# A change to a kernel

A Trainium2 kernel in Tile. Each change is traced through the code before it is run; then its result is given, and at the end why.

## The inputs

From the reference program:

~~~python
D_MODEL = 2048
BATCH = 1
SEQ = 256
DEPTH = 1
PLE_DIM = 256
N_HEADS = 16
HEAD_DIM = 128
D_ATTN = N_HEADS * HEAD_DIM
D_RNN = ((4 * D_MODEL // 3 + 255) // 256) * 256
N_RNN_BLOCKS = 16
RNN_BLOCK = D_RNN // N_RNN_BLOCKS
CONV_WIDTH = 4
LRU_C = 8.0
D_FF = ((8 * D_MODEL + 3 * 256 - 1) // (3 * 256)) * 256
Q_BLOCK = 128
EPS = 1e-6
IN_WIDTHS = (D_RNN, D_RNN, D_ATTN, D_ATTN, D_ATTN, D_MODEL, D_MODEL)
D_IN = sum(IN_WIDTHS)
IN_SPLIT_POINTS = tuple(int(v) for v in np.cumsum(IN_WIDTHS)[:-1])
DEPTH_2 = 2
D_MIX = D_MODEL
A_HEADS = 4
A_HEAD_DIM = 128
A_QK_HALF = A_HEAD_DIM // 2
D_A = A_HEADS * A_HEAD_DIM
B_HEADS = 8
B_HEAD_DIM = 128
D_B = B_HEADS * B_HEAD_DIM
DILATED_PATTERNS = ((128, 1), (512, 4), (2048, 16))
D_C = D_MIX - D_A - D_B
CONV_WIDTH_2 = 31
BLOCK = 128
N_BUCKETS = 32
MAX_DISTANCE = 2048
N_ATTN_HEADS = A_HEADS + B_HEADS
ALPHA = (2 * DEPTH_2) ** 0.25
BETA = (8 * DEPTH_2) ** -0.25
EPS_2 = 1e-5
D_IN_2 = sum(IN_SIZES)
def setup_inputs(seed=0):
    out = dict(first_inputs(seed))
    for name, value in second_inputs(seed + 1).items():
        if name != "x":
            out[name + "_2"] = value
    return out
def setup_inputs(seed=0):
    import zlib
    import numpy as np
    out = dict(_drawn_inputs(seed))
    spreads = {}
    factors = {'g_mix': 5.259,
     'b_rg_a': 8.0,
     'b_rg_x': 8.0,
     'q_gain': 8.0,
     'k_gain': 8.0,
     'g_ffn': 4.262,
     'g_ple': 27.907,
     'diff_lambda_2': 6.755,
     'diff_head_gain_2': 43.367,
     'conv_b_2': 8.0,
     'conv_ln_g_2': 41.856,
     'conv_ln_b_2': 38.124}
    for name, (base, spread) in spreads.items():
        noise = np.random.default_rng([zlib.crc32(name.encode()), seed]).standard_normal(out[name].shape)
        drawn = base * np.exp(spread * noise) if base else spread * noise
        out[name] = __import__('jax').numpy.asarray(drawn.astype(out[name].dtype))
    for name, factor in factors.items():
        out[name] = (out[name] * factor).astype(out[name].dtype)
    return out
~~~

## The kernel

This version passes the check below. Parts that the changes do not touch are left out, as marked.

~~~python
import math
from collections import deque
from contextlib import ExitStack
import numpy as np
import concourse.bass as bass
from concourse import mybir
from concourse._compat import with_exitstack
F32 = mybir.dt.float32
F32R = mybir.dt.float32r
AF = mybir.ActivationFunctionType
OP = mybir.AluOpType
AX = mybir.AxisListType
T = 256
D = 2048
KD = D // 128
D_RNN = 2816
KR = D_RNN // 128
RNN_BLOCK = 176
H1 = 16
D_FF = 5632
KF = D_FF // 128
EPS = 1e-6
EPS_2 = 1e-5
LRU_C = 8.0
DEPTH_2 = 2
A_H, B_H = 4, 8
TAPS = 31
ALPHA = (2 * DEPTH_2) ** 0.25
N_BUCKETS = 32
MAX_DISTANCE = 2048
NEG = -1e30
G = 8
LA = 3
N_CHUNKS = 7852
NT = -(-N_CHUNKS // G)
COL_XR, COL_GR, COL_Q, COL_K, COL_V, COL_GA, COL_GB = 0, 22, 44, 60, 76, 92, 108
C2_AQ, C2_AK, C2_AV, C2_AG = 0, 4, 8, 12
C2_BQ, C2_BK, C2_BV, C2_BG = 16, 24, 32, 40
C2_CU, C2_CGLU, C2_CG = 48, 52, 56
VW = 512
VEC = {}
def _vec_layout():
    at = 0
    for name, n in (
        ("g_mix", KD), ("conv_w", 4 * KR), ("conv_b", KR), ("b_rg_a", KR), ("b_rg_x", KR),
        ("lru_lambda", KR), ("q_gain", 1), ("k_gain", 1), ("g_ffn", KD), ("g_ple", KD),
        ("head_gain0", 1), ("head_gain1", 1), ("dw0", 4 * TAPS), ("dw1", 4 * TAPS),
        ("cb0", 4), ("cb1", 4), ("clg0", 4), ("clg1", 4), ("clb0", 4), ("clb1", 4),
        ("ln0", 2 * KD), ("ln1", 2 * KD), ("lam0", 256), ("lam1", 256),
    ):
        VEC[name] = (at, n)
        at += n
    return at
NV = _vec_layout()
def rg_span(m):
    lo = (m * 128) // RNN_BLOCK * RNN_BLOCK
    hi = min(((m * 128 + 127) // RNN_BLOCK + 1) * RNN_BLOCK, D_RNN)
    return range(lo // 128, (hi - 1) // 128 + 1)
@with_exitstack
def hybrid_kernel(ctx, tc, wst, xin, pin, vec, cst, relb, onehot, out, order):
    nc = tc.nc
    V, S, PE = nc.vector, nc.scalar, nc.tensor
    fix = ctx.enter_context(tc.tile_pool(name="fix", bufs=1))
    pool = ctx.enter_context(tc.tile_pool(name="pool", bufs=1))
    wp = ctx.enter_context(tc.tile_pool(name="wp", bufs=1))
    ps = ctx.enter_context(tc.tile_pool(name="ps", bufs=1, space=bass.MemoryType.PSUM))
    dram = ctx.enter_context(tc.tile_pool(name="dram", bufs=1, space=bass.MemoryType.DRAM))
    ctx.enter_context(tc.manual_schedule(engines={mybir.EngineType.PE}))
    SETS = {AF.Ln: "natural_log_exp_and_others", AF.Exp: "natural_log_exp_and_others",
            AF.Sigmoid: "sigmoid_and_others", AF.Tanh: "sigmoid_and_others",
            AF.Silu: "silu_and_others", AF.Sqrt: "sqrt_and_others",
            AF.Gelu_apprx_tanh: "gelu_apprx_tanh_and_others"}
    epoch = {"set": None, "ins": []}
    after = mybir.DependencyInfo(mybir.DependencyClass.NoSync, mybir.DependencyReason.DATA)
    def act(o, i, func, **kw):
        if func not in SETS:
            return S.activation(o, i, func, **kw)
        if SETS[func] != epoch["set"]:
            p = S.preload_act_table_set(SETS[func]).ins
            for q in epoch["ins"]:
                tc.add_manual_dep(p, q.name, after, reason="table order")
            epoch["set"], epoch["ins"] = SETS[func], [p]
        r = S.activation(o, i, func, **kw)
        tc.add_manual_dep(r.ins, epoch["ins"][0].name, after, reason="table order")
        epoch["ins"].append(r.ins)
        return r
    uid = [0]
    def nm(s):
        uid[0] += 1
        return f"{s}_{uid[0]}"
    def ct(dt=F32, cols=256):
        return pool.tile([128, cols], dt, name=nm("c"), tag="c", bufs=107)
    def wt(cols=384):
        return pool.tile([128, cols], F32, name=nm("w"), tag="w", bufs=11)
    def st(cols=2):
        return pool.tile([128, cols], F32, name=nm("s"), tag="s", bufs=24)
    def pm(cols=256):
        return ps.tile([128, cols], F32, name=nm("pm"), tag="mm", bufs=4)
    def pa(cols=512):
        return ps.tile([128, cols], F32, name=nm("pa"), tag="at", bufs=2)
    def pst(cols=512):
        return ps.tile([128, cols], F32, name=nm("pst"), tag="st", bufs=2)
    x = fix.tile([128, KD, T], F32, name="x")
    sv = fix.tile([128, NV], F32, name="sv")
    cs = fix.tile([128, 640], F32, name="cs")
    gm = fix.tile([128, KD], F32, name="gm")
# ... lines 107 to 110 left out
    onesD = fix.tile([128, 128], F32, name="onesD")
    ones5 = fix.tile([128, 128], F32, name="ones5")
    ones1 = fix.tile([128, 128], F32, name="ones1")
    negones = fix.tile([128, 128], F32, name="negones")
    e6 = fix.tile([128, 1], F32, name="e6")
    e5 = fix.tile([128, 1], F32, name="e5")
    one = fix.tile([128, 1], F32, name="one")
# ... lines 118 to 121 left out
    def vcol(name, j=0):
        at, n = VEC[name]
        assert j < n
        return sv[:, at + j:at + j + 1]
    hi_t, lo_t = {}, {}
    state = {"prep": LA + 1}
    def prep(t):
        raw = wp.tile([128, G * 128], F32, name=nm("raw"), tag="raw", bufs=LA + 2)
        nc.sync.dma_start(raw, wst[t])
        h = wp.tile([128, G * 128], F32R, name=nm("whi"), tag="whi", bufs=LA + 1)
        lo = wp.tile([128, G * 128], F32R, name=nm("wlo"), tag="wlo", bufs=LA + 1)
        n = 2 if t == 0 else 1
        for j in range(n):
            s = slice(j * G * 128 // n, (j + 1) * G * 128 // n)
            with tc.high_priority():
                act(h[:, s], raw[:, s], AF.Copy)
                V.tensor_tensor(lo[:, s], raw[:, s], h[:, s].bitcast(F32), op=OP.subtract)
        hi_t[t], lo_t[t] = h, lo
    def wnext(key, kr, mc, n=1):
        i = len(order)
        t, c = divmod(i, G)
        assert c + n <= G
        while state["prep"] <= min(t + LA, NT - 1):
            prep(state["prep"])
            state["prep"] += 1
        for j in range(n):
            order.append((key, kr, mc + j))
        for old in [o for o in hi_t if o < t]:
            del hi_t[old], lo_t[old]
        s = slice(c * 128, (c + n) * 128)
        return hi_t[t][:, s], lo_t[t][:, s]
    def mm3(o, w, a, first, last):
        wh, wl = w
        ah, al = a
        PE.matmul(o, wh, ah, start=first, stop=False)
        PE.matmul(o, wh, al, start=False, stop=False)
        PE.matmul(o, wl, ah, start=False, stop=last)
    sides = deque()
    def nothing():
        pass
    def side(n=1):
        for _ in range(n):
            if sides:
                sides.popleft()()
    def flush():
        while sides:
            sides.popleft()()
    def proj(key, mc, ops, krs=None, cols=256):
        o = pm(cols)
        krs = list(krs if krs is not None else range(len(ops)))
        for j, (kr, a) in enumerate(zip(krs, ops)):
            mm3(o, wnext(key, kr, mc), a, j == 0, j == len(ops) - 1)
        return o
    def proj4(keys, ops, cols=256, hooks={}):
        os = [pm(cols) for _ in keys]
        for kr, a in enumerate(ops):
            if kr in hooks:
                hooks[kr]()
            for o, (key, mc) in zip(os, keys):
                mm3(o, wnext(key, kr, mc), a, kr == 0, kr == len(ops) - 1)
        return os
    def vproj(key, mc, ops, scale_cols, sides_between=True):
        os = [pm(512) for _ in range(2)]
        for kr, (ah, al) in enumerate(ops):
            wh, wl = wnext(key, kr, mc, 4)
            first, last = kr == 0, kr == len(ops) - 1
            for b, o in enumerate(os):
                tb = slice(b * 128, (b + 1) * 128)
                PE.matmul(o, ah[:, tb], wh, start=first, stop=False)
                PE.matmul(o, ah[:, tb], wl, start=False, stop=False)
                PE.matmul(o, al[:, tb], wh, start=False, stop=last)
            if sides_between and kr % 4 == 3:
                side()
        v = []
        for b, o in enumerate(os):
            row = []
            for j in range(2):
                t = ct()
                src = o[:, j * 256:(j + 1) * 256]
                if scale_cols is None:
                    act(t, src, AF.Copy)
                else:
                    act(t, src, AF.Copy, scale=scale_cols[:, b:b + 1])
                row += [t[:, 0:128], t[:, 128:256]]
            v.append(row)
        return v
    def split(src):
        h, lo = ct(F32R), ct(F32R)
        act(h, src, AF.Copy)
        V.tensor_tensor(lo, src, h.bitcast(F32), op=OP.subtract)
        return h, lo
    def split_g(src, gcol):
        h, lo = ct(F32R), ct(F32R)
        act(h, src, AF.Copy, scale=gcol)
        V.scalar_tensor_tensor(lo, src, gcol, h.bitcast(F32), op0=OP.mult, op1=OP.subtract)
        return h, lo
    def rsqrt(ms, eps, mk):
        y0, s = mk(), mk()
        act(y0, ms, AF.Ln, bias=eps_t[eps])
        act(y0, y0, AF.Exp, scale=-0.5)
        epoch["ins"].append(act(s, y0, AF.Square).ins)
        V.scalar_tensor_tensor(s, ms, eps, s, op0=OP.add, op1=OP.mult)
        V.tensor_scalar(s, s, -0.5, 1.5, op0=OP.mult, op1=OP.add)
        V.tensor_tensor(y0, y0, s, op=OP.mult)
        return y0
    def add_sq(acc, src, first, E=V):
        if first:
            return act(acc, src, AF.Square)
        t = ct()
        r = act(t, src, AF.Square)
        E.tensor_tensor(acc, acc, t, op=OP.add)
        return r
    def rms_scale(acc):
        p = pst()
        PE.matmul(p[:, :256], onesD, acc, start=True, stop=True)
        return rsqrt(p[:, :256], EPS, ct)
    for t in range(KD // 2):
        if t <= LA:
            prep(t)
        nc.sync.dma_start(x[:, 2 * t:2 * t + 2], xin[:, 2 * t:2 * t + 2])
    ops, acc = [], ct()
    for k in range(KD):
        h, lo = ct(F32R), ct(F32R)
        V.tensor_scalar(h, x[:, k], gm[:, k:k + 1], None, op0=OP.mult)
        behind = V.scalar_tensor_tensor(lo, x[:, k], gm[:, k:k + 1], h.bitcast(F32), op0=OP.mult, op1=OP.subtract)
        ops.append((h, lo))
        with tc.high_priority():
            behind_s = add_sq(acc, x[:, k], k == 0, nc.gpsimd)
    rr = {}
    def late_loads():
        nc.sync.dma_start(sv, vec)
        nc.sync.dma_start(cs, cst[:, :640])
    def token_scale():
        rr["R"] = rms_scale(acc)
        pc = pst()
        for b in range(2):
            PE.matmul(pc[:, 2 * b:2 * b + 2], acc[:, b * 128:(b + 1) * 128], onesD[:, 0:2], start=True, stop=True)
        rr["Rc"] = rsqrt(pc[:, 0:4:2], EPS, st)
    first4 = proj4([("w_in", COL_XR), ("w_in", COL_GR), ("w_in", COL_XR + 1), ("w_in", COL_GR + 1)], ops,
                   hooks={3: late_loads, 13: token_scale})
    R, Rc = rr["R"], rr["Rc"]
    sp = pool.tile([128, KR], F32, name="sp")
    cneg = pool.tile([128, KR], F32, name="cneg")
    cpos = pool.tile([128, KR], F32, name="cpos")
# ... lines 266 to 270 left out
    qscale = pool.tile([128, 1], F32, name="qscale")
# ... lines 272 to 276 left out
    V.tensor_tensor(sp, sp, cpos, op=OP.add)
    V.tensor_scalar(cneg, sp, -LRU_C, None, op0=OP.mult)
    V.tensor_scalar(cpos, sp, LRU_C, None, op0=OP.mult)
    nlams, gcols = [], []
    for layer in range(DEPTH_2):
        lam_init = 0.8 - 0.6 * math.exp(-0.3 * layer)
        nlam, gcol = fix.tile([128, 1], F32, name=f"nlam{layer}"), fix.tile([128, 1], F32, name=f"gcol{layer}")
# ... lines 284 to 289 left out
        V.tensor_tensor(nlam, ls[:, 1:2], ls[:, 0:1], op=OP.subtract)
        V.tensor_scalar(nlam, nlam, -lam_init, None, op0=OP.add)
        V.tensor_scalar(gcol, vcol(f"head_gain{layer}"), 1.0 - lam_init, None, op0=OP.mult)
        nlams.append(nlam)
        gcols.append(gcol)
    stack.close()
    xc, xcs, gr, rt, it, yr = {}, {}, {}, {}, {}, {}
    def xr_job(m):
        o = first4[2 * m] if m < 2 else proj("w_in", COL_XR + m, ops)
        pad = wt(259)
        V.memset(pad[:, 0:3], 0.0)
        with tc.high_priority():
            V.tensor_tensor(pad[:, 3:259], o, R, op=OP.mult)
        c = ct()
        V.tensor_scalar(c, pad[:, 0:256], vcol("conv_w", m), vcol("conv_b", m), op0=OP.mult, op1=OP.add)
        for k in range(1, 4):
            V.scalar_tensor_tensor(c, pad[:, k:k + 256], vcol("conv_w", k * KR + m), c, op0=OP.mult, op1=OP.add)
        xc[m], xcs[m] = c, split(c)
    def gr_job(m):
        o = first4[2 * m + 1] if m < 2 else proj("w_in", COL_GR + m, ops)
        gr[m] = ct()
        with tc.high_priority():
            V.tensor_tensor(gr[m], o, R, op=OP.mult)
    def rg_job(m):
        span = rg_span(m)
        for key, d, b in (("rg_a", rt, "b_rg_a"), ("rg_x", it, "b_rg_x")):
            o = proj(key, m, [xcs[k] for k in span], span)
            d[m] = ct()
            with tc.high_priority():
                act(d[m], o, AF.Copy)
        for k in [k for k in xcs if all(k not in rg_span(mm) for mm in range(m + 1, KR))]:
            del xcs[k]
    at = {}
    def lru(ms):
        tt = {}
        def sig(ms):
            for m in ms:
                act(rt[m], rt[m], AF.Sigmoid, bias=vcol("b_rg_a", m))
                act(it[m], it[m], AF.Sigmoid, bias=vcol("b_rg_x", m))
        def tanh():
            for m in ms:
                tt[m] = ct()
                act(tt[m], rt[m], AF.Tanh, scale=cpos[:, m:m + 1])
                V.tensor_tensor(it[m], it[m], xc.pop(m), op=OP.mult)
        def decay():
            for m in ms:
                act(rt[m], rt[m], AF.Exp, scale=cneg[:, m:m + 1])
                s = ct()
                act(s, rt[m], AF.Square)
                V.scalar_tensor_tensor(tt[m], s, 1.0, tt[m], op0=OP.add, op1=OP.mult)
        def gelu():
            for m in ms:
                act(gr[m], gr[m], AF.Gelu_apprx_tanh)
        def root():
            for m in ms:
                act(tt[m], tt[m], AF.Sqrt)
                V.tensor_tensor(it[m], it[m], tt[m], op=OP.mult)
        def scan(ms):
            for m in ms:
                V.tensor_tensor_scan(tt[m], rt[m], it[m], initial=0.0, op0=OP.mult, op1=OP.add)
                V.tensor_tensor(gr[m], gr[m], tt[m], op=OP.mult)
                yr[m] = split(gr[m])
                del gr[m], rt[m], it[m], tt[m]
        h = (len(ms) + 1) // 2
        sides.extend([lambda: sig(ms[:h]), lambda: sig(ms[h:]), tanh, decay, gelu, root,
                      lambda: scan(ms[:h]), lambda: scan(ms[h:])])
    ready, batch = 0, []
    for m in range(KR):
# ... lines 358 to 361 left out
        while ready < KR and rg_span(ready)[-1] <= m - (m < KR - 1):
            rg_job(ready)
            side()
            batch.append(ready)
            ready += 1
            if len(batch) == 4 or ready == KR:
                lru(tuple(batch))
                batch = []
    assert ready == KR
    gates = {}
    def gate_job(m, col):
        o = proj("w_in", col + m, ops)
        t = ct()
        with tc.high_priority():
            V.tensor_tensor(t, o, R, op=OP.mult)
        gates[m] = t
    for m in range(KD):
        gate_job(m, COL_GA)
        side()
    flush()
    for m in range(KD):
        act(gates[m], gates[m], AF.Sigmoid)
    yrl = [yr.pop(m) for m in range(KR)]
    for m in range(KD):
        o = proj("w_rnn_out", m, yrl)
        V.tensor_tensor(gates[m], o, gates[m], op=OP.mult)
    mixr = dict(gates)
    gates.clear()
    del yrl
    def head_norm(src, gcol):
        s = ct()
        act(s, src, AF.Square)
        p = pst()
        PE.matmul(p[:, :256], ones1, s, start=True, stop=True)
        return p
    def head_job(col, gcol):
        o = proj("w_in", col, ops)
        q = ct()
        with tc.high_priority():
            V.tensor_tensor(q, o, R, op=OP.mult)
        s = ct()
        act(s, q, AF.Square)
        def fin():
            p = pst()
            PE.matmul(p[:, :256], ones1, s, start=True, stop=True)
            r = rsqrt(p[:, :256], EPS, ct)
            V.scalar_tensor_tensor(q, q, gcol, r, op0=OP.mult, op1=OP.mult)
        return q, fin
    yo = {}
    def stick_stages(h, q, k, v0, v1):
        d = {}
        def s1():
            p = pa()
            PE.matmul(p[:, 0:256], k[:, 0:128], q, start=True, stop=True)
            PE.matmul(p[:, 256:384], k[:, 128:256], q[:, 128:256], start=True, stop=True)
            z, t = wt(), wt()
            V.tensor_tensor(z, p[:, :384], maskneg, op=OP.add)
            act(t, z, AF.Abs)
            act(t, t, AF.Exp, scale=-1.0)
            act(t, t, AF.Ln, bias=one)
            V.scalar_tensor_tensor(t, z, 0.0, t, op0=OP.max, op1=OP.add)
            d["z"], d["t"] = z, t
        def s2():
            p = pa()
            t, z = d["t"], d["z"]
            PE.matmul(p[:, 0:256], negtri, t[:, 0:256], start=True, stop=False)
            PE.matmul(p[:, 128:256], negones, t[:, 256:384], start=False, stop=True)
            PE.matmul(p[:, 256:384], negtri, t[:, 256:384], start=True, stop=True)
            V.tensor_tensor(z, p[:, :384], z, op=OP.add)
            act(z, z, AF.Exp)
        def s3():
            p = pa()
            w = d["z"]
            PE.matmul(p[:, 0:256], v0, w[:, 0:256], start=True, stop=False)
            PE.matmul(p[:, 128:256], v1, w[:, 256:384], start=False, stop=True)
            yo[h] = split(p[:, 0:256])
            d.clear()
        return s1, s2, s3
    def interleave(stages):
        n = len(stages)
        k = len(stages[0])
        def step(i):
            for j in range(k - 1, -1, -1):
                if 0 <= i - 2 * j < n:
                    stages[i - 2 * j][j]()
        return [lambda i=i: step(i) for i in range(n + 2 * (k - 1))]
    for g in range(4):
        qs, ks = [], []
        late = []
        for lst, col, gc in ((qs, COL_Q, qscale), (ks, COL_K, vcol("k_gain"))):
            for j in range(4):
                q, fin = head_job(col + 4 * g + j, gc)
                lst.append(q)
                side()
                late.append(fin)
                if len(late) > 1:
                    late.pop(0)()
        v = vproj("w_in", COL_V + 4 * g, ops, Rc)
        late.pop(0)()
        flush()
        sides.extend(interleave([stick_stages(4 * g + j, qs[j], ks[j], v[0][j], v[1][j]) for j in range(4)]))
    del qs, ks, v, q, fin
    for m in range(KD):
        gate_job(m, COL_GB)
        side()
    flush()
    for m in range(KD):
        act(gates[m], gates[m], AF.Sigmoid)
    del ops
    yol = [yo.pop(h) for h in range(H1)]
    mix = []
    for m in range(KD):
        o = proj("w_attn_out", m, yol)
        V.tensor_tensor(gates[m], o, gates[m], op=OP.mult)
        V.tensor_tensor(gates[m], gates[m], mixr[m], op=OP.add)
        mix.append(split(gates[m]))
    gates.clear()
    mixr.clear()
    del yol
    ops = []
    acc = ct()
    for m in range(KD):
        o = proj("w_o", m, mix)
        V.tensor_tensor(x[:, m], o, x[:, m], op=OP.add)
        ops.append(split_g(x[:, m], vcol("g_ffn", m)))
        add_sq(acc, x[:, m], m == 0)
    del mix
    R = None
    bias = {}
    scratch = dram.tile([A_H + B_H, 128, 384], F32, name="scratch")
    rel_sb = pool.tile([N_BUCKETS, A_H + B_H], F32, name="rel_sb")
    nc.gpsimd.dma_start(rel_sb, relb)
    bt = {}
    def bias_load():
        oh = pool.tile([N_BUCKETS, 384], F32, name="oh", tag="w", bufs=11)
        nc.gpsimd.dma_start(oh, onehot)
        la, lb = wt(), wt()
        nc.gpsimd.dma_start(la, cst[:, 640:1024])
        nc.gpsimd.dma_start(lb, cst[:, 1024:1408])
        bt.update(oh=oh, la=la, lb=lb)
    def bias_rows(h):
        bt[h] = pool.tile([N_BUCKETS, 128], F32, name=nm("rb"), tag="c", bufs=107)
        V.tensor_copy(bt[h], rel_sb[:, h:h + 1].to_broadcast([N_BUCKETS, 128]))
    def bias_head(h):
        p = pa()
        PE.matmul(p[:, :384], bt.pop(h), bt["oh"], start=True, stop=True)
        r = wt()
        V.tensor_tensor(r, p[:, :384], bt["la" if h < A_H else "lb"], op=OP.add)
        nc.gpsimd.dma_start(scratch[h], r)
        bias[h] = ct()
        sc = scratch[h]
        nc.gpsimd.dma_start(bias[h], bass.AP(tensor=sc.tensor, offset=sc.offset + 127, ap=[[383, 128], [1, 256]]))
    sides.append(bias_load)
    sides.append(lambda: bias_rows(0))
    for h in range(A_H + B_H):
        sides.append(lambda h=h: (bias_rows(h + 1) if h + 1 < A_H + B_H else None, bias_head(h)))
    half = KF // 2
    for hf in range(2):
        hid = []
        for f in range(half):
            m = hf * half + f
            og = proj("w_ffn_gu", m, ops)
            ou = proj("w_ffn_gu", KF + m, ops) if R is None else None
            R = R if ou is None else rms_scale(acc)
            s = ct()
# ... lines 527 to 530 left out
            V.tensor_tensor(s, ou, s, op=OP.mult)
            hid.append(split(s))
        if hf:
            ops2, acc = [], ct()
            del ops
            psplit = []
            for k in range(2):
                t = ct()
                nc.gpsimd.dma_start(t, pin[:, k])
                psplit.append(split(t))
        for m in range(KD):
            o = proj("w_ffn_down", m, hid, range(hf * half, (hf + 1) * half))
            t = ct()
            V.tensor_tensor(t, o, R, op=OP.mult)
            V.tensor_tensor(x[:, m], x[:, m], t, op=OP.add)
            if hf:
                ops2.append(split_g(x[:, m], vcol("g_ple", m)))
                add_sq(acc, x[:, m], m == 0)
        del hid
    flush()
    bt.clear()
    ops = ops2
    del ops2
    pp = []
    for m in range(KD):
        o = proj("w_ple_proj", m, psplit)
        t = ct()
        act(t, o, AF.Copy)
        pp.append(t)
    R = rms_scale(acc)
    nops = []
    for m in range(KD):
        o = proj("w_ple_gate", m, ops)
        t = ct()
        V.tensor_tensor(t, o, R, op=OP.mult)
        act(t, t, AF.Sigmoid)
        V.tensor_tensor(t, t, pp[m], op=OP.mult)
        V.tensor_tensor(x[:, m], x[:, m], t, op=OP.add)
        nops.append(split(x[:, m]))
    ops = nops
    del nops, pp, psplit
    def softmax(p, h, scale):
        s = wt()
        b = bias[h]
        V.scalar_tensor_tensor(s[:, 0:256], p[:, 0:256], scale, b, op0=OP.mult, op1=OP.add)
        V.scalar_tensor_tensor(s[:, 256:384], p[:, 256:384], scale, b[:, 128:256], op0=OP.mult, op1=OP.add)
        mx, l = st(), st()
        V.reduce_max(mx[:, 0:1], s[:, 0:256], axis=AX.X)
        V.reduce_max(mx[:, 1:2], s[:, 256:384], axis=AX.X)
        V.tensor_scalar(mx, mx, -1.0, None, op0=OP.mult)
        act(s[:, 0:256], s[:, 0:256], AF.Exp, bias=mx[:, 0:1], accum_out=l[:, 0:1])
        act(s[:, 256:384], s[:, 256:384], AF.Exp, bias=mx[:, 1:2], accum_out=l[:, 1:2])
        V.reciprocal(l, l)
        return s, l
    def scale_rows(s, l):
        V.tensor_scalar(s[:, 0:256], s[:, 0:256], l[:, 0:1], None, op0=OP.mult)
        V.tensor_scalar(s[:, 256:384], s[:, 256:384], l[:, 1:2], None, op0=OP.mult)
    def scores(q, k, lo, hi):
        p = pa()
        PE.matmul(p[:, 0:256], q[lo:hi, 128:256], k[lo:hi, :], start=True, stop=True)
        PE.matmul(p[:, 256:384], q[lo:hi, 0:128], k[lo:hi, 0:128], start=True, stop=True)
        return p
    def transposed(s):
        p = pa()
        PE.transpose(p[:, 0:128], s[:, 256:384], ident)
        PE.transpose(p[:, 128:256], s[:, 0:128], ident)
        PE.transpose(p[:, 256:384], s[:, 128:256], ident)
        w = wt()
        act(w, p[:, :384], AF.Copy)
        return w
    def weighted(w, v0, v1):
        p = pa()
        PE.matmul(p[:, 0:256], v0, w[:, 0:256], start=True, stop=False)
        PE.matmul(p[:, 128:256], v1, w[:, 256:384], start=False, stop=True)
        return p[:, 0:256]
    def dil_stages(h, q, k, v0, v1, res):
        d = {}
        def s1():
            d["s"], l = softmax(scores(q, k, 0, 128), A_H + h, 128.0 ** -0.5)
            scale_rows(d["s"], l)
        def s2():
            d["w"] = transposed(d.pop("s"))
        def s3():
            o = weighted(d.pop("w"), v0, v1)
            t = ct()
            V.tensor_copy(t, o)
            res[h] = t
        return s1, s2, s3
    def diff_stages(h, q, k, v0, v1, nlam, gcol, res):
        d = {}
        def s1():
            d["a"], l = softmax(scores(q, k, 0, 64), h, 64.0 ** -0.5)
            scale_rows(d["a"], l)
        def s1b():
            s, l = softmax(scores(q, k, 64, 128), h, 64.0 ** -0.5)
            a = d["a"]
            V.tensor_tensor(l, l, nlam.to_broadcast([128, 2]), op=OP.mult)
            V.scalar_tensor_tensor(a[:, 0:256], s[:, 0:256], l[:, 0:1], a[:, 0:256], op0=OP.mult, op1=OP.add)
            V.scalar_tensor_tensor(a[:, 256:384], s[:, 256:384], l[:, 1:2], a[:, 256:384], op0=OP.mult, op1=OP.add)
        def s2():
            d["w"] = transposed(d.pop("a"))
        def s3():
            o = weighted(d.pop("w"), v0, v1)
            t, s = ct(), ct()
            act(t, o, AF.Copy)
            act(s, o, AF.Square)
            d["t"], d["s"] = t, s
        def s4():
            t = d.pop("t")
            p = pst()
            PE.matmul(p[:, :256], ones1, d.pop("s"), start=True, stop=True)
            r = rsqrt(p[:, :256], EPS_2, ct)
            V.scalar_tensor_tensor(t, t, gcol, r, op0=OP.mult, op1=OP.mult)
            res[h] = t
        return s1, s1b, s2, s3, s4
    for layer in range(DEPTH_2):
        W = f"w_in_2_{layer}"
# ... lines 648 to 650 left out
        dq = deque()
        def folded(o):
            wgb = st()
            t = ct()
            with tc.high_priority():
                V.tensor_copy(wgb, o[:, 256:258])
                V.tensor_scalar(wgb[:, 0:1], wgb[:, 0:1], -1.0, None, op0=OP.mult)
                V.scalar_tensor_tensor(t, ln["mean"], wgb[:, 0:1], o[:, 0:256], op0=OP.mult, op1=OP.add)
            V.tensor_tensor(t, t, ln["r"], op=OP.mult)
            return t, wgb[:, 1:2]
        def glu(c, u, g):
            s = ct()
            act(s, g[0], AF.Sigmoid, **({} if g[1] is None else {"bias": g[1]}))
            pad = wt(286)
            V.memset(pad[:, 0:30], 0.0)
            if u[1] is None:
                V.tensor_tensor(pad[:, 30:286], u[0], s, op=OP.mult)
            else:
                V.scalar_tensor_tensor(pad[:, 30:286], u[0], u[1], s, op0=OP.add, op1=OP.mult)
            hp.append(pad)
            a = ct()
            cacc.append(a)
            def tap(k):
                wcol = vcol(f"dw{layer}", 4 * k + c)
                if k == 0:
                    V.tensor_scalar(a, pad[:, 0:256], wcol, vcol(f"cb{layer}", c), op0=OP.mult, op1=OP.add)
                else:
                    V.scalar_tensor_tensor(a, pad[:, k:k + 256], wcol, a, op0=OP.mult, op1=OP.add)
            for k in range(TAPS):
                dq.append(lambda k=k: tap(k))
        def bg(n):
            for _ in range(n):
                if dq:
                    dq.popleft()()
        if layer:
            o4 = proj4([(W, C2_CU), (W, C2_CGLU), (W, C2_CU + 1), (W, C2_CGLU + 1)], dgs, 258, {2: stats})
            o4 = [folded(o) for o in o4]
            ops = []
            for c in range(4):
                if c > 1:
                    o4 += [folded(proj(W, col + c, dgs, cols=258)) for col in (C2_CU, C2_CGLU)]
                glu(c, o4[2 * c], o4[2 * c + 1])
                for m in range(4 * c, 4 * c + 4):
                    normed(m, nc.gpsimd if m % 2 else V)
                    ops.append(split(x[:, m]))
            del dgs, o4
        else:
            for c in range(4):
                glu(c, (proj(W, C2_CU + c, ops), None), (proj(W, C2_CGLU + c, ops), None))
        def plain(col):
            o = proj(W, col, ops)
            t = ct()
            with tc.high_priority():
                act(t, o, AF.Copy)
            return t
        aq, ak = [], []
        for lst, col in ((aq, C2_AQ), (ak, C2_AK)):
            for j in range(A_H):
                lst.append(plain(col + j))
                bg(4)
        av = vproj(W, C2_AV, ops, None)
        bg(16)
        res_a, res_b = {}, {}
        sides.extend(interleave([diff_stages(h, aq[h], ak[h], av[0][h], av[1][h], nlam, gcol, res_a) for h in range(A_H)]))
        del aq, ak, av
        cn = {}
        def conv_sum():
            s = ct()
            V.tensor_tensor(s, cacc[0], cacc[1], op=OP.add)
            V.tensor_tensor(s, s, cacc[2], op=OP.add)
            V.tensor_tensor(s, s, cacc[3], op=OP.add)
            cn["s"] = s
        def conv_center():
            p = pst()
            PE.matmul(p[:, :256], ones5, cn.pop("s"), start=True, stop=True)
            for c in range(4):
                V.tensor_tensor(cacc[c], cacc[c], p[:, :256], op=OP.subtract)
            q = ct()
            for c in range(4):
                add_sq(q, cacc[c], c == 0)
            cn["q"] = q
        def conv_norm():
            p = pst()
            PE.matmul(p[:, :256], ones5, cn.pop("q"), start=True, stop=True)
            r = rsqrt(p[:, :256], EPS_2, ct)
            for c in range(4):
                V.tensor_tensor(cacc[c], cacc[c], r, op=OP.mult)
        for g in range(2):
            bq, bk = [], []
            for lst, col in ((bq, C2_BQ), (bk, C2_BK)):
                for j in range(4):
                    lst.append(plain(col + 4 * g + j))
                    bg(5 if g == 0 else 4)
                    side()
            bv = vproj(W, C2_BV + 4 * g, ops, None)
            bg(16)
            assert not sides
            seq = interleave([dil_stages(4 * g + j, bq[j], bk[j], bv[0][j], bv[1][j], res_b) for j in range(4)])
            if g == 1:
                assert not dq
                hp.clear()
                conv_sum()
                seq.insert(3, conv_center)
                seq.insert(6, conv_norm)
            sides.extend(seq)
            del bq, bk, bv
        pre = {}
        for c in range(4):
            for name, col in (("cg", C2_CG), ("ag", C2_AG), ("bg", C2_BG)):
                pre[name, c] = plain(col + c)
                side()
        assert not sides
        flush()
        yops, sc = [], []
        def gated(key, kr, value):
            t = pre.pop(key)
            act(t, t, AF.Silu)
            V.tensor_tensor(t, value, t, op=OP.mult)
            yops.append((kr, split(t)))
        for h in range(4, B_H):
            o = proj(W, C2_BG + h, ops)
            if h == 4:
                for c in range(4):
                    act(cacc[c], cacc[c], AF.Silu, bias=vcol(f"clb{layer}", c), scale=vcol(f"clg{layer}", c))
                    sc.append(split(cacc[c]))
                late = []
            t = ct()
            act(t, o, AF.Silu)
            V.tensor_tensor(t, res_b.pop(h), t, op=OP.mult)
            late.append((4 + h, split(t)))
            gated(("ag", h - 4), h - 4, res_a.pop(h - 4))
            gated(("bg", h - 4), h, res_b.pop(h - 4))
        for c in range(4):
            gated(("cg", c), 12 + c, proj(f"conv_pw_2_{layer}", c, sc))
        yops += late
        del sc, late, t
        cacc.clear()
        del ops
        last = layer == DEPTH_2 - 1
        lnat = VEC[f"ln{layer}"][0]
        accd, accq = ct(), ct()
        shift = ct()
        krs = [kr for kr, _ in yops]
        yo2 = [a for _, a in yops]
        dgs = []
        def centred(m):
            if m == 0:
                V.tensor_copy(accd, x[:, 0])
                act(accq, x[:, 0], AF.Square)
            elif m < KD - 1:
                V.tensor_tensor(accd, accd, x[:, m], op=OP.add)
                add_sq(accq, x[:, m], False)
            if not last:
                h, lo = ct(F32R, 258), ct(F32R, 258)
                gb = sv[:, lnat + 2 * m:lnat + 2 * m + 2]
                act(h[:, 0:256], x[:, m], AF.Copy, scale=gb[:, 0:1])
                V.tensor_copy(h[:, 256:258], gb)
                V.scalar_tensor_tensor(lo[:, 0:256], x[:, m], gb[:, 0:1], h[:, 0:256].bitcast(F32),
                                       op0=OP.mult, op1=OP.subtract)
                V.tensor_tensor(lo[:, 256:258], gb, h[:, 256:258].bitcast(F32), op=OP.subtract)
                dgs.append((h, lo))
        for m in range(KD):
            o = proj(f"w_out_2_{layer}", m, yo2, krs)
            if m == 0:
                V.scalar_tensor_tensor(x[:, 0], x[:, 0], ALPHA, o, op0=OP.mult, op1=OP.add)
                continue
            if m == 1:
                p = pst()
                PE.matmul(p[:, :256], ones1, x[:, 0], start=True, stop=True)
                act(shift, p[:, :256], AF.Copy)
                V.tensor_tensor(x[:, 0], x[:, 0], shift, op=OP.subtract)
                centred(0)
# ... lines 823 to 829 left out
        ln = {}
        def stats():
            pd, pq = pst(), pst()
            PE.matmul(pd[:, 0:256], onesD, accd, start=True, stop=False)
            PE.matmul(pq[:, 0:256], onesD, accq, start=True, stop=False)
            PE.matmul(pd[:, 0:256], onesD, x[:, KD - 1], start=False, stop=True)
            PE.matmul(pq[:, 0:256], onesD, sq, start=False, stop=True)
            var, mean = ct(), ct()
            act(var, pd[:, 0:256], AF.Square)
            act(mean, pd[:, 0:256], AF.Copy)
            V.tensor_tensor(var, pq[:, 0:256], var, op=OP.subtract)
            ln["mean"], ln["r"] = mean, rsqrt(var, EPS_2, ct)
        def normed(m, E=V, E2=V):
            E.tensor_tensor(x[:, m], x[:, m], ln["mean"], op=OP.subtract)
            E2.tensor_tensor(x[:, m], x[:, m], ln["r"], op=OP.mult)
            act(x[:, m], x[:, m], AF.Identity, bias=sv[:, lnat + 2 * m + 1:lnat + 2 * m + 2],
                scale=sv[:, lnat + 2 * m:lnat + 2 * m + 1])
        if last:
            stats()
            for m in range(KD):
                E = nc.gpsimd if m % 4 == 3 else V
# ... lines 851 to 853 left out
def _bucket(d):
    d = np.maximum(d, 0)
    exact = N_BUCKETS // 2
    df = np.maximum(d, 1).astype(np.float64)
    large = exact + (np.log(df / exact) / math.log(MAX_DISTANCE / exact) * (N_BUCKETS - exact)).astype(np.int64)
    return np.where(d < exact, d, np.minimum(large, N_BUCKETS - 1))
# ... lines 860 to 875 left out
    def put(name, z):
        at, n = VEC[name]
        v[:, at:at + n] = np.asarray(z).reshape(n, 128).T
# ... lines 879 to 897 left out
    for key, name in (("rg_a", "w_rg_a"), ("rg_x", "w_rg_x")):
# ... lines 899 to 904 left out
    for i, (key, kr, mc) in enumerate(order):
        w[i // G, :, i % G] = mats[key][kr * 128:(kr + 1) * 128, mc * 128:(mc + 1) * 128]
    return w.reshape(NT, 128, G * 128)
def kernel(**inputs):
# ... lines 909 to 913 left out
    def ein(name, shape):
        return nc.dram_tensor(name, shape, F32, kind="ExternalInput").ap()
# ... lines 916 to 918 left out
    out = nc.dram_tensor("out_dram", (128, KD, T), F32, kind="ExternalOutput").ap()
# ... lines 920 to 937 left out
~~~

## The check

Each version is built for the chip and then run in the instruction-level simulator with its race detector on. The run must end, and the outputs must be finite and agree with the reference within bounds. A version can fail by a data race, a semaphore race, a deadlock, NaN or inf, wrong values, a read of memory that it has not written, or a refusal by the build. The simulator fills memory that was never written with NaN and refuses most reads of bytes that still belong to an earlier tile. Tile gives a tile its slot at its first write; tiles of one tag take their slots in the order in which the code first writes them, while other ready work may be reordered; a deadlock over slots is found when the kernel is built.

## Change 1, to the kernel above

~~~diff
--- before.py
+++ after.py
@@ -33,6 +33,7 @@
 LA = 3
 N_CHUNKS = 7852
 NT = -(-N_CHUNKS // G)
+NC, NP = 38, 38
 COL_XR, COL_GR, COL_Q, COL_K, COL_V, COL_GA, COL_GB = 0, 22, 44, 60, 76, 92, 108
 C2_AQ, C2_AK, C2_AV, C2_AG = 0, 4, 8, 12
 C2_BQ, C2_BK, C2_BV, C2_BG = 16, 24, 32, 40
@@ -88,8 +89,13 @@
     def nm(s):
         uid[0] += 1
         return f"{s}_{uid[0]}"
-    def ct(dt=F32, cols=256):
-        return pool.tile([128, cols], dt, name=nm("c"), tag="c", bufs=107)
+    def ct(cols=256):
+        return pool.tile([128, cols], F32, name=nm("c"), tag="c", bufs=NC)
+    def pair():
+        return pool.tile([128, 516], F32R, name=nm("p"), tag="p", bufs=NP)
+    def pair_ct():
+        t = pool.tile([128, 516], F32, name=nm("p"), tag="p", bufs=NP)
+        return t[:, 0:256], t[:, 256:512]
     def wt(cols=384):
         return pool.tile([128, cols], F32, name=nm("w"), tag="w", bufs=11)
     def st(cols=2):
@@ -152,10 +158,19 @@
         return hi_t[t][:, s], lo_t[t][:, s]
     def mm3(o, w, a, first, last):
         wh, wl = w
-        ah, al = a
-        PE.matmul(o, wh, ah, start=first, stop=False)
-        PE.matmul(o, wh, al, start=False, stop=False)
-        PE.matmul(o, wl, ah, start=False, stop=last)
+        PE.matmul(o[:, 0:512], wh, a[:, 0:512], start=first, stop=False)
+        PE.matmul(o[:, 0:256], wl, a[:, 0:256], start=False, stop=last)
+    def mm3_gb(o, w, a, first, last):
+        wh, wl = w
+        PE.matmul(o, wh, a[:, 0:258], start=first, stop=False)
+        PE.matmul(o, wh, a[:, 258:516], start=False, stop=False)
+        PE.matmul(o, wl, a[:, 0:258], start=False, stop=last)
+    def total(o):
+        t = ct()
+        with tc.high_priority():
+            act(t, o[:, 256:512], AF.Copy)
+            V.tensor_tensor(t, t, o[:, 0:256], op=OP.add)
+        return t
     sides = deque()
     def nothing():
         pass
@@ -166,30 +181,30 @@
     def flush():
         while sides:
             sides.popleft()()
-    def proj(key, mc, ops, krs=None, cols=256):
-        o = pm(cols)
+    def proj(key, mc, ops, krs=None, gb=False):
+        o = pm(258 if gb else 512)
         krs = list(krs if krs is not None else range(len(ops)))
         for j, (kr, a) in enumerate(zip(krs, ops)):
-            mm3(o, wnext(key, kr, mc), a, j == 0, j == len(ops) - 1)
-        return o
-    def proj4(keys, ops, cols=256, hooks={}):
-        os = [pm(cols) for _ in keys]
+            (mm3_gb if gb else mm3)(o, wnext(key, kr, mc), a, j == 0, j == len(ops) - 1)
+        return o if gb else total(o)
+    def proj4(keys, ops, gb=False, hooks={}):
+        os = [pm(258 if gb else 512) for _ in keys]
         for kr, a in enumerate(ops):
             if kr in hooks:
                 hooks[kr]()
             for o, (key, mc) in zip(os, keys):
-                mm3(o, wnext(key, kr, mc), a, kr == 0, kr == len(ops) - 1)
-        return os
+                (mm3_gb if gb else mm3)(o, wnext(key, kr, mc), a, kr == 0, kr == len(ops) - 1)
+        return os if gb else [total(o) for o in os]
     def vproj(key, mc, ops, scale_cols, sides_between=True):
         os = [pm(512) for _ in range(2)]
-        for kr, (ah, al) in enumerate(ops):
+        for kr, a in enumerate(ops):
             wh, wl = wnext(key, kr, mc, 4)
             first, last = kr == 0, kr == len(ops) - 1
             for b, o in enumerate(os):
                 tb = slice(b * 128, (b + 1) * 128)
-                PE.matmul(o, ah[:, tb], wh, start=first, stop=False)
-                PE.matmul(o, ah[:, tb], wl, start=False, stop=False)
-                PE.matmul(o, al[:, tb], wh, start=False, stop=last)
+                PE.matmul(o, a[:, tb], wh, start=first, stop=False)
+                PE.matmul(o, a[:, tb], wl, start=False, stop=False)
+                PE.matmul(o, a[:, 256 + b * 128:384 + b * 128], wh, start=False, stop=last)
             if sides_between and kr % 4 == 3:
                 side()
         v = []
@@ -206,15 +221,17 @@
             v.append(row)
         return v
     def split(src):
-        h, lo = ct(F32R), ct(F32R)
+        a = pair()
+        h, lo = a[:, 0:256], a[:, 256:512]
         act(h, src, AF.Copy)
         V.tensor_tensor(lo, src, h.bitcast(F32), op=OP.subtract)
-        return h, lo
+        return a
     def split_g(src, gcol):
-        h, lo = ct(F32R), ct(F32R)
+        a = pair()
+        h, lo = a[:, 0:256], a[:, 256:512]
         act(h, src, AF.Copy, scale=gcol)
         V.scalar_tensor_tensor(lo, src, gcol, h.bitcast(F32), op0=OP.mult, op1=OP.subtract)
-        return h, lo
+        return a
     def rsqrt(ms, eps, mk):
         y0, s = mk(), mk()
         act(y0, ms, AF.Ln, bias=eps_t[eps])
@@ -241,10 +258,11 @@
         nc.sync.dma_start(x[:, 2 * t:2 * t + 2], xin[:, 2 * t:2 * t + 2])
     ops, acc = [], ct()
     for k in range(KD):
-        h, lo = ct(F32R), ct(F32R)
+        a = pair()
+        h, lo = a[:, 0:256], a[:, 256:512]
         V.tensor_scalar(h, x[:, k], gm[:, k:k + 1], None, op0=OP.mult)
         behind = V.scalar_tensor_tensor(lo, x[:, k], gm[:, k:k + 1], h.bitcast(F32), op0=OP.mult, op1=OP.subtract)
-        ops.append((h, lo))
+        ops.append(a)
         with tc.high_priority():
             behind_s = add_sq(acc, x[:, k], k == 0, nc.gpsimd)
     rr = {}
@@ -313,10 +331,7 @@
     def rg_job(m):
         span = rg_span(m)
         for key, d, b in (("rg_a", rt, "b_rg_a"), ("rg_x", it, "b_rg_x")):
-            o = proj(key, m, [xcs[k] for k in span], span)
-            d[m] = ct()
-            with tc.high_priority():
-                act(d[m], o, AF.Copy)
+            d[m] = proj(key, m, [xcs[k] for k in span], span)
         for k in [k for k in xcs if all(k not in rg_span(mm) for mm in range(m + 1, KR))]:
             del xcs[k]
     at = {}
@@ -500,7 +515,7 @@
         nc.gpsimd.dma_start(lb, cst[:, 1024:1408])
         bt.update(oh=oh, la=la, lb=lb)
     def bias_rows(h):
-        bt[h] = pool.tile([N_BUCKETS, 128], F32, name=nm("rb"), tag="c", bufs=107)
+        bt[h] = pool.tile([N_BUCKETS, 128], F32, name=nm("rb"), tag="c", bufs=NC)
         V.tensor_copy(bt[h], rel_sb[:, h:h + 1].to_broadcast([N_BUCKETS, 128]))
     def bias_head(h):
         p = pa()
@@ -553,10 +568,7 @@
     del ops2
     pp = []
     for m in range(KD):
-        o = proj("w_ple_proj", m, psplit)
-        t = ct()
-        act(t, o, AF.Copy)
-        pp.append(t)
+        pp.append(proj("w_ple_proj", m, psplit))
     R = rms_scale(acc)
     nops = []
     for m in range(KD):
@@ -683,12 +695,12 @@
                 if dq:
                     dq.popleft()()
         if layer:
-            o4 = proj4([(W, C2_CU), (W, C2_CGLU), (W, C2_CU + 1), (W, C2_CGLU + 1)], dgs, 258, {2: stats})
+            o4 = proj4([(W, C2_CU), (W, C2_CGLU), (W, C2_CU + 1), (W, C2_CGLU + 1)], dgs, True, {2: stats})
             o4 = [folded(o) for o in o4]
             ops = []
             for c in range(4):
                 if c > 1:
-                    o4 += [folded(proj(W, col + c, dgs, cols=258)) for col in (C2_CU, C2_CGLU)]
+                    o4 += [folded(proj(W, col + c, dgs, gb=True)) for col in (C2_CU, C2_CGLU)]
                 glu(c, o4[2 * c], o4[2 * c + 1])
                 for m in range(4 * c, 4 * c + 4):
                     normed(m, nc.gpsimd if m % 2 else V)
@@ -698,11 +710,7 @@
             for c in range(4):
                 glu(c, (proj(W, C2_CU + c, ops), None), (proj(W, C2_CGLU + c, ops), None))
         def plain(col):
-            o = proj(W, col, ops)
-            t = ct()
-            with tc.high_priority():
-                act(t, o, AF.Copy)
-            return t
+            return proj(W, col, ops)
         aq, ak = [], []
         for lst, col in ((aq, C2_AQ), (ak, C2_AK)):
             for j in range(A_H):
@@ -801,14 +809,15 @@
                 V.tensor_tensor(accd, accd, x[:, m], op=OP.add)
                 add_sq(accq, x[:, m], False)
             if not last:
-                h, lo = ct(F32R, 258), ct(F32R, 258)
+                a = pair()
+                h, lo = a[:, 0:258], a[:, 258:516]
                 gb = sv[:, lnat + 2 * m:lnat + 2 * m + 2]
                 act(h[:, 0:256], x[:, m], AF.Copy, scale=gb[:, 0:1])
                 V.tensor_copy(h[:, 256:258], gb)
                 V.scalar_tensor_tensor(lo[:, 0:256], x[:, m], gb[:, 0:1], h[:, 0:256].bitcast(F32),
                                        op0=OP.mult, op1=OP.subtract)
                 V.tensor_tensor(lo[:, 256:258], gb, h[:, 256:258].bitcast(F32), op=OP.subtract)
-                dgs.append((h, lo))
+                dgs.append(a)
         for m in range(KD):
             o = proj(f"w_out_2_{layer}", m, yo2, krs)
             if m == 0:
~~~

### Trace

1. Hunks in order.
 - Constants: `NC, NP = 38, 38`.
 - Allocators: `ct` loses its dtype and goes from 107 to NC slots. `pair` and the unused `pair_ct` are new, tag "p", 516 columns, NP slots.
 - `mm3`: two matmuls, N=512 and N=256. `mm3_gb`: three of N=258. `total`: adds the two bank halves into a `ct`.
 - `proj`/`proj4`: `pm(512)`, and they return an SBUF tile unless `gb`.
 - `vproj`: slices of one pair tile.
 - `split`, `split_g` and the first loop: write halves of a pair.
 - `rg_job`, the `pp` loop and `plain`: use the output of `proj` directly.
 - `bias_rows`: bufs=NC.
 - Layer-1 calls: `gb=True`. `centred`: halves 0:258 and 258:516.

2. `mm3` values. `PE.matmul(o[:, 0:512], wh, a[:, 0:512], start=first...)` gives wh·ah in columns 0:256 and wh·al in 256:512. The second matmul adds wl·ah into 0:256. Their sum in `total` is the old three-term sum. For kr=0 the start clears the bank, and the second matmul adds where the bits are set. N=512 fp32 is 2048 B, exactly one bank, within the Trainium skill's PSUM rule of one matmul output per bank. Closes.

3. Do columns 256:512, whose last matmul has `stop=False`, read correctly? The Trainium skill's PSUM page says last_mm has no observable effect. The final matmul of the group also carries stop on the same bank. Closes.

4. `total`: ScalarE reads o[:, 256:512] and writes t, then VectorE reads t and o[:, 0:256]. The second instruction depends on t, so it follows the first and they cannot collide on the bank. Only one of its inputs is in PSUM. Legal.

5. PSUM banks: mm 4 + at 2 + st 2 = 8, each one bank before and after. `pm(258)` is 1032 B. Closes.

6. `vproj`: for b=0 the low half is 256:384, for b=1 it is 384:512; both lie in `lo`. The `gb` pairs use 258:516, and `mm3_gb` reads exactly 0:258 and 258:516. With `gb`, `folded` reads o[:, 256:258] and 0:256 as before. In layer 1 `ops` for `vproj` and `plain` come from `split(x[:, m])`, not from dgs. No unwritten column (512:516 for split pairs) is read. Closes.

7. Consumers of the new SBUF outputs: `xr_job` and `gr_job` multiply by R; `rg_job` stores the tile as d[m], later modified in place. `first4` holds four `ct` tiles until m=1. All are plain fp32 and complete. No printed `ct(F32R)` remains. Lines 527 to 530 and 823 to 829 are left out.

8. Pair slots, NP=38. RNN phase: ops 16 + yr 22 = 38, with xcs gone before the last scan. Attention: ops 16 + yo 16. FFN half 0: ops 16 + hid 22 = 38. FFN half 1 after `del ops`: hid 22 + psplit 2 + ops2. At m=14 ops2 wants 22+2+15 = 39. Does that lock? `proj("w_ffn_down", 15, hid, ...)` needs only pm and weight slots and does not read ops2[14], so PE finishes and hid is released. It is a delay only. Later: ops 16 + yops 16 + sc 4 = 36; yops 16 + dgs 16 = 32. Closes.

9. `ct` slots, NC=38. Gate B end: mixr 16 + gates 16 (the last `t` among them) + R + `total` = 34. Layer 0, end of the `pre` loop: bias 12 (layer 1 reads them again), cacc 4, res_a 4, res_b 8, pre 12 = 40. That is above 38. Does it lock? After pre[8] and the side that writes res_b[6], 38 are held. pre[9] waits, but its matmuls write pm, and the following `weighted` on PE frees two bv tiles. pre[10] then waits again.

10. What frees a slot then? `gated(("ag", 0), ...)` runs Silu in place and `V.tensor_tensor(t, value, t)`, after which res_a[0] has no reader. Neither needs a new `ct`. The pair written by `split(t)` queues behind the late pair, but the multiply does not. The Silu preload waits on the Exp/Ln epoch, whose softmax and conv_norm instructions are complete by then. `sc` also releases four cacc tiles. PE has pm slots for pre[10], pre[11] and the next projection. Readers that can run free up to ten slots, so step 9's excess is survivable if ready later work is taken; it remains a risk of a slot deadlock, not a proof of one.

11. RNN phase in `ct`: at the first `lru` about six m's hold xc and gr (12), four hold rt and it (8), plus R: 21. The following trips add 4 each while the eight sides drain. The rate depends partly on lines 358 to 361, which are left out. At two or three sides per trip the peak lies near 33 to 37. Open but probably fits.

12. SBUF bytes per partition, without any padding.
 - fix: x 16384; sv with NV = 1076 columns, 4304; cs 2560; gm 64; four ones tiles 2048; e6, e5, one 12; nlam and gcol 16. Sum 25388.
 - pool besides c and p: sp, cneg, cpos 264; qscale 4; rel_sb 48; w 11·1536 = 16896; s 24·8 = 192. Sum 17404.
 - wp: 5·4096 + 2·4·4096 = 53248.
 - Together: 96040.

13. Old c tag: widest tile 258 columns, 1032 B; 107·1032 = 110424, total 206464. Padded to 32 B: 107·1056 = 112992, and the small tiles grow by about a kilobyte, giving near 210 KB. It fits in 224 − 16 = 208 KiB = 212992 B, as the Trainium skill's SBUF page counts it.

14. New: c 38·1024 = 38912, p 38·2064 = 78432, sum 117344. Total 96040 + 117344 = 213384, which is 392 B over 212992 before any padding. Padded, p is 38·2080 = 79040, s is 24·32 = 768 and each one-column tile is 32 B, so the excess is about 2 KB. Can anything offset it? No printed hunk shrinks w, wp or fix, and tiles in left-out lines only add. The skill gives the limit as approximate, which leaves some doubt.

15. Weighing. The arithmetic of the split matmuls, the bank use and the column ranges close. Pair slots close at exactly 38. The `ct` budget is exceeded at 40 but appears resolvable. The SBUF total exceeds the usable partition on every schedule and is met at allocation, ahead of any simulated run. The forecast is that the build finds no space for the pools; a slot deadlock is second.

Verdict before the run: the build refuses it (chance of passing: 27 in 100).

### Result

The version was refused by the build.

~~~text
ValueError: Not enough space for pool "wp" with 52 kb per partition, max_allocated=0 in MemoryType.SB. There was 50.03125 kb per partition left
  Pool allocated at kernel.py:66
  line 931, in kernel: hybrid_kernel(tc, *[aps[n] for n in shapes], out, order)
~~~

## Trying a fix

Step 14 found this fault. Pool "wp" asks 52 kb (13 tiles of 4 kb), and 50.03125 kb is left: 2016 B short. `NP = 38` cannot shrink, since `ops` plus 22 `hid` pairs need it. Two `raw` slots return 8192 B, enough also for step 9's 40 `ct` tiles.

~~~diff
--- before.py
+++ after.py
@@ -34,5 +34,5 @@
 N_CHUNKS = 7852
 NT = -(-N_CHUNKS // G)
-NC, NP = 38, 38
+NC, NP = 42, 38
 COL_XR, COL_GR, COL_Q, COL_K, COL_V, COL_GA, COL_GB = 0, 22, 44, 60, 76, 92, 108
 C2_AQ, C2_AK, C2_AV, C2_AG = 0, 4, 8, 12
@@ -133,5 +133,5 @@
     state = {"prep": LA + 1}
     def prep(t):
-        raw = wp.tile([128, G * 128], F32, name=nm("raw"), tag="raw", bufs=LA + 2)
+        raw = wp.tile([128, G * 128], F32, name=nm("raw"), tag="raw", bufs=LA)
         nc.sync.dma_start(raw, wst[t])
         h = wp.tile([128, G * 128], F32R, name=nm("whi"), tag="whi", bufs=LA + 1)
~~~

"wp" now needs 11 tiles, 45056 B; four more `ct` slots leave 51232 − 4096 = 47136 B, so 2080 B stay free. A `raw` slot waits only for the two instructions that write `h` and `lo`, so three slots close no cycle. `NC` of 42 covers the 40 tiles of the `pre` loop and the following `o`. Left-out tiles and the exactly filled `NP` slots remain the risks; passing is more likely than not. Chance of passing: 70 in 100.

The patched version passed the check.

The patch cures the fault for the check: the pools fit and the run ends; it was not run on a chip. It gives up some load-ahead, as `raw` falls from five slots to three. By the arithmetic `LA + 1` alone frees enough, so whether `NC` needed raising is not proven. The forecast's "only for the two instructions" is false for tile 0: `n = 2 if t == 0 else 1` makes four. Its "exactly filled `NP` slots" is false too: `ops2` brings the demand to 39 pairs at m=14 and 40 at m=15, and the last ones wait for `hid`.

## Why change 1 failed

All open SBUF pools share the bytes of each partition, and each tag takes its padded widest tile times its `bufs`. Before the change tag "c" took 107·1056 = 112992 B. The two tags take 38·1024 + 38·2080 = 117952 B, 4960 B more. The earlier kernel had only 4960 − 2016 = 2944 B left once "wp" was placed.

On a chip. The build refuses this version, so no program exists and nothing reaches a chip.

The trace in hindsight. The forecast was right. Step 14 decided it: 392 B over unpadded, "about 2 KB" padded. The printed tiles padded to 32 B give 1856 B over 208 KiB, of the message's 2016 B; the skill gives that limit as approximate. The result settles that step's doubt about the approximate limit.

False: step 15's "Pair slots close at exactly 38". Step 8 itself counts 39 at m=14, and m=15 asks for 22 + 2 + 16 = 40. Only the wait for `hid` covers it. Step 8 is also false where it says that `proj("w_ffn_down", 15, hid, ...)` "needs only pm and weight slots": that holds for its matmuls, but `total` now takes a `ct` tile as well. The patched version keeps `NP` at 38 and builds, so that wait resolves.

Step 11 rested on left-out lines, and step 10's "up to ten slots" on a guess. Whether `NC` 38 locks stays open, because the patched version raised it to 42 and so never met step 9's excess.

To carry over. When a change adds a tag or alters a tag's widest tile or its `bufs`, multiply each tag's padded widest tile by its `bufs`, add the pools that are open together, and compare the growth in bytes with the spare space; the pool refused may be one the change never touched.
